# A change to a kernel

A Trainium2 kernel in raw Bass. Each change is traced through the code before it is run; then its result is given, and at the end why.

## The inputs

From the reference program:

~~~python
D_MODEL = 1024
BATCH = 1
SEQ = 256
DEPTH = 2
N_HEADS = 16
HEAD_DIM = D_MODEL // N_HEADS
N_MIXERS = 2
DILATED_GROUPS = ((128, 1), (512, 4), (2048, 16))
N_DIL_GROUPS = len(DILATED_GROUPS)
N_KV_HEADS = 4
Q_PER_KV = N_HEADS // N_KV_HEADS
Q_BLOCK = 128
GRID_W = 64
ROPE_THETA = 10000.0
D_FF = (7 * D_MODEL) // 2
N_EXPERTS = 8
TOP_K = 2
N_MOD = 6
EPS = 1e-6
NEG_INF = -1e30
kernel_name = 'hybrid_dilated_axial_moe_encoder'
_drawn_inputs = setup_inputs
def setup_inputs(seed: int = 0) -> dict:
    key = jax.random.key(seed)
    ks = jax.random.split(key, 18)
    f32 = jnp.float32
    D = D_MODEL
    def nrm(k, shape, fan_in):
        return jax.random.normal(k, shape, f32) * (fan_in ** -0.5)
    return {
        'x': jax.random.normal(ks[0], (BATCH, SEQ, D), f32),
        'c': jax.random.normal(ks[1], (BATCH, D), f32),
        'mod_w': nrm(ks[2], (DEPTH, D, N_MOD * D), D),
        'mod_b': 0.02 * jax.random.normal(ks[3], (DEPTH, N_MOD * D), f32),
        'norm_g': 1.0 + 0.02 * jax.random.normal(ks[4], (DEPTH, 4, D), f32),
        'l0_w_in': nrm(ks[5], (D, N_DIL_GROUPS * 3 * D), D),
        'l0_w_out': nrm(ks[6], (D, D), D),
        'l0_ffn_w_gate': nrm(ks[7], (D, D_FF), D),
        'l0_ffn_w_up': nrm(ks[8], (D, D_FF), D),
        'l0_ffn_w_down': nrm(ks[9], (D_FF, D), D_FF),
        'l1_w_in': nrm(ks[10], (D, D + 2 * N_KV_HEADS * HEAD_DIM), D),
        'l1_q_norm_g': 1.0 + 0.02 * jax.random.normal(ks[11], (HEAD_DIM,), f32),
        'l1_k_norm_g': 1.0 + 0.02 * jax.random.normal(ks[12], (HEAD_DIM,), f32),
        'l1_w_out': nrm(ks[13], (D, D), D),
        'l1_router_w': nrm(ks[14], (D, N_EXPERTS), D),
        'l1_exp_w_gate': nrm(ks[15], (N_EXPERTS, D, D_FF), D),
        'l1_exp_w_up': nrm(ks[16], (N_EXPERTS, D, D_FF), D),
        'l1_exp_w_down': nrm(ks[17], (N_EXPERTS, D_FF, D), D_FF),
    }
def setup_inputs(seed=0):
    import zlib
    import numpy as np
    out = dict(_drawn_inputs(seed))
    spreads = {}
    factors = {'l1_q_norm_g': 3.654, 'l1_k_norm_g': 3.653}
    for name, (base, spread) in spreads.items():
        noise = np.random.default_rng([zlib.crc32(name.encode()), seed]).standard_normal(out[name].shape)
        drawn = base * np.exp(spread * noise) if base else spread * noise
        out[name] = __import__('jax').numpy.asarray(drawn.astype(out[name].dtype))
    for name, factor in factors.items():
        out[name] = (out[name] * factor).astype(out[name].dtype)
    return out
~~~

## The kernel

This version passes the check below. Parts that the changes do not touch are left out, as marked.

~~~python
from contextlib import ExitStack
import numpy as np
import concourse.bass as bass
from concourse import mybir
F32 = mybir.dt.float32
F32R = mybir.dt.float32r
BF16 = mybir.dt.bfloat16
I32 = mybir.dt.int32
ALU = mybir.AluOpType
ACT = mybir.ActivationFunctionType
AX = mybir.AxisListType.X
DGE_RING = 3072
# ... lines 13 to 18 left out
P = 128
D = 1024
T = 256
NT = T // P
KC = D // P
NH = 16
DH = D // NH
# ... lines 26 to 29 left out
FF = 3584
NE = 8
NEXTRA = 3
NPASS = NE + NEXTRA
# ... lines 34 to 36 left out
BANK = 512
RAW = 6
SPL = 3
# ... lines 40 to 42 left out
N_QKV_HALF = NG * 3 * 2
M_WO0 = M_QKV + 2 * N_QKV_HALF
M_FFN = M_WO0 + 4
NHALF = FF // 256
M_IN1 = M_FFN + 3 * NHALF
N_IN1 = 6
V_FFN = 8
M_WO1 = M_IN1 + N_IN1
# ... lines 51 to 57 stand in the diff
    c = np.zeros((P, NCONST), np.float32)
    c[:, C_ID:C_ID + P] = np.eye(P)
    c[:, C_ONE:C_ONE + P] = 1.0
    c[:, C_UP:C_UP + P] = np.triu(np.ones((P, P)), 1)
    c[:, C_IOTA:C_IOTA + P] = np.arange(P)
    c[:, C_DESC:C_DESC + NE] = NE - np.arange(NE)
    c[:, C_EI:C_EI + NE] = np.arange(NE)
    q = DH // 4
    freq = (np.float32(10000.0) ** (-np.arange(q, dtype=np.float32) / q)).astype(np.float32)
    for tt in range(NT):
        t = tt * P + np.arange(P)
        for n, pos in enumerate((t // GRID_W, t % GRID_W)):
# ... lines 70 to 76 left out
        for g, dil in enumerate(DILATIONS):
# ... lines 78 to 81 left out
def slope(h):
    return float(np.exp2(np.float32(-8.0 * (h + 1) / NH)))
def build(nc, dram, out):
    ctx = ExitStack()
    with ctx:
        def sb(name, shape, dt=F32):
            return ctx.enter_context(nc.sbuf_tensor(name, shape, dt))
        def sem(name):
            return ctx.enter_context(nc.semaphore(name))
# ... lines 91 to 93 left out
        mraw = [sb(f"mraw{i}", [P, D]) for i in range(MRAW)]
# ... lines 95 to 134 left out
        hhi = sb("hhi", [P, BANK], F32R)
        hlo = sb("hlo", [P, BANK], F32R)
        yacc = arena[:, 4096:6144].rearrange("p (t c) -> p t c", t=NT)
        ye = arena[:, 6144:7168]
        xg = arena[:, 7168:8192].rearrange("p (k t) -> p k t", k=KC)
        Sel = arena[:, 8192:8448].rearrange("p (t s) -> p t s", t=NT)
        Sg = arena[:, 8448:8704].rearrange("p (t s) -> p t s", t=NT)
        SgT = arena[:, 8704:8960]
# ... lines 143 to 145 left out
        cur = sb("cur", [P, 8])
        warm = sb("warm", [P, 1])
        idf = sb("idf", [P, 16])
        ids = sb("ids", [1, 16], I32)
# ... lines 150 to 158 left out
        ident = cst[:, C_ID:C_ID + P]
        ones = cst[:, C_ONE:C_ONE + P]
        upper = cst[:, C_UP:C_UP + P]
        iota = cst[:, C_IOTA:C_IOTA + P]
        ps = ctx.enter_context(nc.psum_tensor("ps", [P, 8 * BANK], F32))
        def bank(b, a=0, z=BANK):
            return ps[:, b * BANK + a:b * BANK + z]
# ... lines 166 to 172 left out
        w_used = sem("w_used")
# ... lines 174 to 191 left out
        alo_done = sem("alo_done")
# ... lines 193 to 195 left out
        gb_done = sem("gb_done")
# ... lines 197 to 211 left out
        silu_done = sem("silu_done")
        h_ready = sem("h_ready")
        t_done = sem("t_done")
        hhi_done = sem("hhi_done")
        hlo_done = sem("hlo_done")
# ... lines 217 to 221 left out
        e_gate = sem("e_gate")
        counted = sem("counted")
        routed = sem("routed")
# ... lines 225 to 228 left out
        selT_e = sem("selT_e")
        gath = sem("gath")
        xg_done = sem("xg_done")
        ye_done = sem("ye_done")
        scat = sem("scat")
        y_add = sem("y_add")
# ... lines 235 to 249 left out
        def _(sp):
            def fetch(s, rr, src, dims):
                waits(sp, lo_done, s - RAW + 1 + 6 * rr)
                k, n = dims
                sp.dma_start(raw[s % RAW][:, :].rearrange("p (k n) -> p k n", k=k), src).then_inc(landed[s % RAW], 16)
            def columns(w, c0, n=256):
                return w[:, bass.ds(c0, n)].rearrange("(k p) c -> p k c", p=P)
            def rows_of(w, r0, n=256):
                return w[bass.ds(r0, n), :].rearrange("(k p) c -> p k c", p=P)
            w_in = dram["l0_w_in"]
            def qkv_group(half, g, rr):
                for n in range(3):
                    for c in range(2):
                        fetch(M_QKV + n * 2 + c, rr, columns(w_in, half * 512 + g * 3 * D + n * D + c * 256),
                              (KC, 256))
            sp.wait_ge(mod_used, 13)
            qkv_group(0, 0, 0)
            sp.dma_start(cst[:, C_DIST:NCONST], dram["consts"][:, C_DIST:NCONST]).then_inc(dist_landed, 16)
            with sp.Fori(1, NG) as g:
                qkv_group(0, g, g)
            with sp.Fori(0, NG) as g:
                qkv_group(1, g, g + NG)
            for k in range(4):
                fetch(M_WO0 + k, 0, rows_of(dram["l0_w_out"], 256 * k), (2, D))
            def gate_up(h, s, rr):
                fetch(s, rr, columns(dram["l0_ffn_w_gate"], h * 256), (KC, 256))
                fetch(s + 1, rr, columns(dram["l0_ffn_w_up"], h * 256), (KC, 256))
            def down(h, s, rr):
                fetch(s, rr, rows_of(dram["l0_ffn_w_down"], h * 256), (2, D))
            gate_up(0, M_FFN, 0)
            with sp.Fori(0, (NHALF - 2) // 2) as i:
                for k in range(2):
                    gate_up(2 * i + k + 1, M_FFN + 2 + 3 * k, i)
                    down(2 * i + k, M_FFN + 4 + 3 * k, i)
            gate_up(NHALF - 1, M_FFN + 3 * NHALF - 4, 0)
            down(NHALF - 2, M_FFN + 3 * NHALF - 2, 0)
            down(NHALF - 1, M_FFN + 3 * NHALF - 1, 0)
            for k in range(N_IN1):
                fetch(M_IN1 + k, 0, columns(dram["l1_w_in"], 256 * k), (KC, 256))
            for k in range(4):
                fetch(M_WO1 + k, 0, rows_of(dram["l1_w_out"], 256 * k), (2, D))
# ... lines 291 to 318 stand in the diff
        @block.gpsimd
        def _(pool):
            def fetch_vector(layer, v):
                for kc in range(KC):
                    waits(pool, mod_used, 48 * layer + 8 * v + kc - MRAW + 1)
                    src = dram["mod_w"][layer, kc * P:(kc + 1) * P, bass.ds(v * D, D)]
                    pool.dma_start(mraw[kc % MRAW][:, :], src).then_inc(mod_landed[kc % MRAW], 16)
            fetch_vector(0, 0)
            with pool.Fori(1, 6) as v:
                fetch_vector(0, v)
            with pool.Fori(0, 6) as v:
                fetch_vector(1, v)
        @block.scalar
        def _(act):
            def high(s, rr=0):
                act.wait_ge(landed[s % RAW], 16 * (s // RAW + 1) + 16 * rr)
                waits(act, w_used, s - SPL + 1 + 6 * rr)
                act.activation(whi[s % SPL][:, :], raw[s % RAW][:, :], ACT.Copy).then_inc(hi_done, 1)
            def squares(c, srcs, wait_for=None):
                act.activation(warm[:, :], ones[:, 0:1], ACT.Sqrt)
# ... lines 339 to 345 left out
            def modulated(k, split=True):
# ... lines 347 to 354 left out
                if split:
                    for q in range(4):
# ... lines 357 to 360 left out
                        act.activation(ahi[:, 2 * q:2 * q + 2, :], ht[:, 2 * q:2 * q + 2, :],
                                       ACT.Copy).then_inc(ahi_done, 1)
            def gate_row(k):
                act.wait_ge(gbp_done, k + 1)
                act.activation(gb[:, :], ps[:, 4 * BANK:6 * BANK], ACT.Copy).then_inc(gb_done, 1)
# ... lines 366 to 375 left out
            act.activation(ccol[:, :], vcol[:, 64:72], ACT.Silu).then_inc(c_act, 1)
# ... lines 377 to 381 left out
            with act.Fori(0, 2) as half:
                for k in range(N_QKV_HALF):
                    g, n, c = k // 6, k // 2 % 3, k % 2
                    act.wait_ge(w_used, k + 1 + N_QKV_HALF * half)
# ... lines 386 to 395 left out
                for t in range(20):
# ... lines 397 to 400 left out
                    if 2 <= t <= 17:
                        u = t - 2
                        act.wait_ge(pt_done, 16 * half + u + 1)
                        act.activation(PT[:, u % 2, 0:BANK], bank(4), ACT.Copy).then_inc(pte_a, 1)
                    if t >= 7 and t % 4 == 3:
                        jp = t // 4 - 1
                        act.wait_ge(pv_done, 16 * half + 4 * jp + 4)
                        act.activation(oT[:, bass.ds(half * 4 + jp, 1), :].rearrange("p a t -> p (a t)"),
                                       bank(6 + jp % 2, 0, T), ACT.Copy).then_inc(o_done, 1)
            def mixer_out(at, m, sub, pairs):
                for q in range(4):
                    act.wait_ge(o_done, pairs - 6 + 2 * q)
                    act.activation(ahi[:, 2 * q:2 * q + 2, :], oT[:, 2 * q:2 * q + 2, :],
                                   ACT.Copy).then_inc(ahi_done, 1)
# ... lines 415 to 427 left out
            def silu(f, used):
                act.wait_ge(w_used, used)
                waits(act, h_ready, f)
                act.activation(sgl, bank(4), ACT.Silu).then_inc(silu_done, 1)
            def hidden_high(f):
                act.wait_ge(t_done, f + 1)
                act.activation(hhi[:, :], bank(6), ACT.Copy).then_inc(hhi_done, 1)
# ... lines 435 to 453 left out
            for k in range(N_IN1):
                act.wait_ge(w_used, M_IN1 + k + 1)
# ... lines 456 to 459 left out
                act.activation(qkv[:, :, k * 256:k * 256 + 256], bank(k % 2).rearrange("p (t c) -> p t c", t=NT),
                               ACT.Copy).then_inc(in1_evac, 1)
                high(M_IN1 + k + SPL)
# ... lines 463 to 465 left out
            for q in range(6):
                act.wait_ge(pt_done, 32 + q + 1)
                src = bank(4 + q % 2)
                if q < 4:
                    ins = act.activation(QT1[:, 2 * q:2 * q + 2, :], src, ACT.Copy, scale=float(DH) ** -0.5)
                else:
                    ins = act.activation(KT1[:, 2 * q - 8:2 * q - 6, :], src, ACT.Copy)
                ins.then_inc(q1_evac, 1)
            for t in range(20):
# ... lines 475 to 480 left out
                                             accum_out=den[:, 2 * u + r:2 * u + r + 1])
                    ins.then_inc(e_done, 1)
                if t >= 5 and t % 2:
                    i = (t - 5) // 2
                    act.wait_ge(pv_done, 32 + 2 * i + 2)
                    act.activation(oT[:, i, :], bank(6 + i % 2, 0, T), ACT.Copy).then_inc(o_done, 1)
            mixer_out(4, M_WO1, 2, 16)
            before_channel(2)
# ... lines 489 to 530 stand in the diff
            def ready(s, rr=0):
                pe.wait_ge(lo_done, s + 1 + 6 * rr)
            def products(dst, stat, mov, start, stop):
                pe.matmul(dst, stat[0], mov[0], start=start, stop=False, skip_group_check=True)
                pe.matmul(dst, stat[0], mov[1], start=False, stop=False, skip_group_check=True)
                return pe.matmul(dst, stat[1], mov[0], start=False, stop=stop, skip_group_check=True)
            def act_T(kc, a, z):
                return ahi[:, kc, a:z], alo[:, kc, a:z]
            def weights(s, a, z):
                return whi[s % SPL][:, a:z], wlo[s % SPL][:, a:z]
            def tokens_by_columns(b, s, rr=0, stage=None):
                ready(s, rr)
                for tt in range(NT):
                    for kc in range(KC):
                        if stage is not None and tt == 0 and kc % 2 == 0:
                            pe.wait_ge(alo_done, 4 * stage + kc // 2 + 1)
                        ins = products(bank(b, tt * 256, tt * 256 + 256), act_T(kc, tt * P, tt * P + P),
                                       weights(s, kc * 256, kc * 256 + 256), kc == 0, kc == KC - 1)
                ins.then_inc(w_used, 1)
            def columns_by_tokens(b, s, rr=0, stage=None):
                ready(s, rr)
                for c in range(2):
                    for kc in range(KC):
                        if stage is not None and c == 0 and kc % 2 == 0:
                            pe.wait_ge(alo_done, 4 * stage + kc // 2 + 1)
                        ins = products(bank(b, c * T, c * T + T), weights(s, kc * 256 + c * P, kc * 256 + c * P + P),
                                       act_T(kc, 0, T), kc == 0, kc == KC - 1)
                ins.then_inc(w_used, 1)
# ... lines 559 to 577 left out
            def spread_gate(sub):
                pe.wait_ge(dg_done, sub + 1)
                for kc in range(KC):
                    ins = pe.matmul(ps[:, 4 * BANK + kc * P:4 * BANK + (kc + 1) * P], ones, dg[:, kc * P:(kc + 1) * P],
                                    start=True, stop=True)
                ins.then_inc(gbp_done, 1)
            pe.wait_ge(vectors, VECTORS)
            pe.transpose(bank(4, 0, 72), rows[0:72, 0, :], ident[0:72, 0:72])
            pe.transpose(bank(4, 128, 224), rows[0:96, 1, :], ident[0:96, 0:96]).then_inc(turned, 1)
# ... lines 587 to 644 left out
            def mixer_out(k, m, sub):
                for j in range(4):
                    pe.wait_ge(alo_done, 4 * k + j + 1)
# ... lines 648 to 659 left out
                    ins.then_inc(w_used, 1)
            mixer_out(1, M_WO0, 0)
            transpose_stream(1, lambda: pe.wait_ge(xn_done, 4))
            def open_banks(n):
                for b in range(n):
                    pe.matmul(bank(b), zb[:, 0:P], zb[:, :], start=True, stop=False, skip_group_check=True)
            def hidden_T(f, dense):
                pe.wait_ge(h_ready, f + 1)
                for fc in range(4):
                    at = (fc % 2 * 256 + fc // 2 * P) if dense else fc * P
                    ins = pe.transpose(bank(6, fc * P, fc * P + P), hsb[:, at:at + P], ident)
                ins.then_inc(t_done, 1)
            def down_tile(f, s, rr, fc0, dense, last=False):
                if fc0 == 0:
                    pe.wait_ge(hlo_done, f + 1)
                ready(s, rr)
                for tt in range(NT if dense else 1):
                    for n in range(2):
                        for k in range(2):
                            fc = (2 * k + tt) if dense else fc0 + k
                            ins = products(bank(2 * tt + n), (hhi[:, fc * P:fc * P + P], hlo[:, fc * P:fc * P + P]),
                                           weights(s, k * D + n * BANK, k * D + n * BANK + BANK), False, last and k == 1)
                    if dense and last and tt == 0:
                        ins.then_inc(first_out, 1)
                ins.then_inc(w_used, 1)
            def dense_step(f, s, rr, V=None):
                pe.wait_ge(silu_done, f)
# ... lines 687 to 731 left out
            for t in range(19):
# ... lines 733 to 745 left out
                if t >= 3:
# ... lines 747 to 750 left out
                    for r in range(2):
                        for tk in range(NT):
                            at = D + NKV * DH + i // 2 * DH
                            ins = pe.matmul(ps[64 * r:64 * r + DH, (6 + i % 2) * BANK + tt * P:
                                               (6 + i % 2) * BANK + tt * P + P],
# ... lines 756 to 759 left out
            def logits_part(q):
                for kc in (2 * q, 2 * q + 1):
                    for tt in range(NT):
                        ins = pe.matmul(bank(6 + tt, 0, NE), ht[:, kc, tt * P:tt * P + P], rw[:, kc, :],
                                        start=(kc == 0), stop=(kc == KC - 1))
# ... lines 765 to 771 left out
            mask = [rt[:, R["mask"] + tt * NE:R["mask"] + tt * NE + NE] for tt in range(NT)]
            for at, first, second in ((0, ones, ones), (NE, upper, None), (2 * NE, ones, upper)):
                pe.matmul(bank(5, at, at + NE), first, mask[0], start=True, stop=second is None)
                if second is not None:
                    ins = pe.matmul(bank(5, at, at + NE), second, mask[1], start=False, stop=True)
            ins.then_inc(counted, 1)
            def gather(p):
                pe.wait_ge(sel_done, p + 1)
                for kc in range(KC):
                    for tt in range(NT):
                        ins = pe.matmul(ps[:, 2 * BANK + kc * P:2 * BANK + (kc + 1) * P], xo[:, tt, kc * P:(kc + 1) * P],
                                        Sel[:, tt, :], start=(tt == 0), stop=(tt == 1))
                    if kc % 4 == 3:
                        ins.then_inc(gath, 1)
            def expert_tiles(b, s, rr):
                for k in range(2):
                    ready(s + k, rr)
                    for kk in range(4):
                        kc = 4 * k + kk
# ... lines 791 to 838 stand in the diff
                dve.wait_ge(hi_done, s + 1 + 6 * rr)
                waits(dve, w_used, s - SPL + 1 + 6 * rr)
                dve.tensor_tensor(wlo[s % SPL][:, :], raw[s % RAW][:, :], whi[s % SPL][:, :].bitcast(F32),
                                  ALU.subtract).then_inc(lo_done, 1)
            def mod_tile(V, kc):
                dve.wait_ge(mod_landed[kc % MRAW], 16 * (2 * V + kc // MRAW + 1))
                src, c = mraw[kc % MRAW][:, :], ccol[:, kc:kc + 1]
                if kc == 0:
                    waits(dve, colsum, V)
                    dve.tensor_scalar(acc[:, :], src, c, None, ALU.mult).then_inc(mod_used, 1)
                else:
                    dve.wait_ge(mod_used, 8 * V + kc)
                    dve.scalar_tensor_tensor(acc[:, :], src, c, acc[:, :], ALU.mult, ALU.add).then_inc(mod_used, 1)
            def mod_store(V, b=7):
                dve.wait_ge(colsum, V + 1)
                dve.tensor_tensor(mcol[:, bass.ds(V, 1), :].rearrange("p a k -> p (a k)"), bank(b, 0, KC),
                                  bcol[:, bass.ds(V * KC, KC)], ALU.add).then_inc(mcol_done, 1)
            def root(c):
                dve.wait_ge(sq_done, 2 * (c + 1))
                dve.tensor_scalar(rms[:, c, :], ss[:, c, :], 1.0 / D, EPS, ALU.mult, ALU.add).then_inc(rs_done, 1)
# ... lines 859 to 861 left out
            def modulation(k):
                dve.wait_ge(mcol_done, k // 2 * 6 + k % 2 * 3 + 2)
                dve.scalar_tensor_tensor(acol[:, k, :], scale_of(k), 1.0, norm_of(k, 0), ALU.add,
# ... lines 865 to 879 left out
            def low_stationary(k):
                for q in range(4):
                    dve.wait_ge(ahi_done, 4 * k + q + 1)
                    dve.tensor_tensor(alo[:, 2 * q:2 * q + 2, :], ht[:, 2 * q:2 * q + 2, :],
                                      ahi[:, 2 * q:2 * q + 2, :].bitcast(F32), ALU.subtract).then_inc(alo_done, 1)
            def diagonals(sub):
                dve.wait_ge(mcol_done, sub // 2 * 6 + sub % 2 * 3 + 3)
                dve.tensor_tensor(gcol[:, sub, :], gate_of(sub), norm_of(sub, 1), ALU.mult).then_inc(gcol_done, 1)
                dve.wait_ge(gcol_done, sub + 1)
                for kc in range(KC):
                    ins = dve.tensor_scalar(dg[:, kc * P:(kc + 1) * P], ident, gcol[:, sub, kc:kc + 1], None, ALU.mult)
                ins.then_inc(dg_done, 1)
            def residual(c, sub, ys):
                root(c)
                dve.wait_ge(gb_done, sub + 1)
# ... lines 895 to 897 left out
                for tt in range(NT):
                    dve.wait_ge(post_t, 2 * sub + tt + 1)
                    dve.tensor_tensor(xs[:, tt, :], xs[:, tt, :], xo[:, tt, :], ALU.add).then_inc(x_new, 1)
# ... lines 901 to 919 left out
            with dve.Fori(0, 2) as half:
# ... lines 921 to 932 left out
                for t in range(19):
                    if t < 16:
# ... lines 935 to 939 left out
                        dve.scalar_tensor_tensor(SB[:, u % 3, :], cst[:, at:at + NG * T], -slope(j),
                                                 ps[:, 2 * (u % 2) * BANK:2 * (u % 2) * BANK + NG * T],
                                                 ALU.mult, ALU.add).then_inc(sb_done, 1)
# ... lines 943 to 953 left out
                    if 2 <= t <= 17:
                        u = t - 2
                        dve.wait_ge(pt_done, 16 * half + u + 1)
                        dve.tensor_copy(PT[:, u % 2, BANK:NG * T], bank(5, 0, NG * T - BANK)).then_inc(pte_v, 1)
# ... lines 958 to 960 left out
            def mixer_out(k, m, c, sub):
                for q in range(4):
                    dve.wait_ge(ahi_done, 4 * k + q + 1)
                    dve.tensor_tensor(alo[:, 2 * q:2 * q + 2, :], oT[:, 2 * q:2 * q + 2, :],
                                      ahi[:, 2 * q:2 * q + 2, :].bitcast(F32), ALU.subtract).then_inc(alo_done, 1)
# ... lines 966 to 977 left out
            def hidden(f, used):
                dve.wait_ge(silu_done, f + 1)
                dve.wait_ge(w_used, used)
                dve.tensor_tensor(hsb, sgl, bank(5), ALU.mult).then_inc(h_ready, 1)
            def hidden_low(f):
                dve.wait_ge(hhi_done, f + 1)
                dve.tensor_tensor(hlo[:, :], bank(6), hhi[:, :].bitcast(F32), ALU.subtract).then_inc(hlo_done, 1)
# ... lines 985 to 1078 left out
            dve.memset(ye, 0.0).then_inc(ye_done, 1)
            dve.memset(SgT, 0.0).then_inc(selT_e, 1)
# ... lines 1081 to 1086 left out
            def slots(v):
                for tt in range(NT):
                    ins = dve.tensor_scalar(Sel[:, tt, :], iota, v[tt], None, ALU.is_equal)
                ins.then_inc(sel_done, 1)
            made = [0]
            def routing(ins):
                made[0] += 1
                ins.then_inc(route, 1)
                dve.wait_ge(route, made[0])
# ... lines 1096 to 1101 left out
            def over_tiles(v):
                return v.unsqueeze(1).broadcast_to([P, NT, NE])
            desc = cst[:, C_DESC:C_DESC + NE]
            dve.wait_ge(logits, 1)
            routing(dve.tensor_copy(r3("L"), ps[:, 6 * BANK:8 * BANK].rearrange("p (t c) -> p t c", t=NT)[:, :, 0:NE]))
            for src, mx, fx, oh in (("L", R_M1, R_F, "oh1"), ("l2", R_M2, R_F2, "oh2")):
                routing(dve.tensor_reduce(per_tile(mx), r3(src), AX, ALU.max))
                routing(dve.tensor_tensor(r3("eq"), r3(src), spread(per_tile(mx)), ALU.is_equal))
                routing(dve.tensor_tensor(r3("cand"), r3("eq"), over_tiles(desc), ALU.mult))
                routing(dve.tensor_reduce(per_tile(fx), r3("cand"), AX, ALU.max))
                routing(dve.tensor_tensor(r3(oh), over_tiles(desc), spread(per_tile(fx)), ALU.is_equal))
                if oh == "oh1":
                    routing(dve.scalar_tensor_tensor(rt[:, R["l2"]:R["l2"] + 16], rt[:, R["oh1"]:R["oh1"] + 16], -BIG,
                                                     rt[:, R["L"]:R["L"] + 16], ALU.mult, ALU.add))
            routing(dve.tensor_tensor(r3("mask"), r3("oh1"), r3("oh2"), ALU.add))
            assert made[0] == R_CHOSEN
            routing(dve.tensor_tensor(per_tile(R_D), per_tile(R_M2), per_tile(R_M1), ALU.subtract))
            assert made[0] == R_DIFF
            dve.wait_ge(counted, 1)
            routing(dve.scalar_tensor_tensor(rt[:, R["rank"]:R["rank"] + 16], bank(5, NE, 3 * NE), 1.0,
                                             rt[:, R["mask"]:R["mask"] + 16], ALU.add, ALU.mult))
            routing(dve.tensor_scalar(rt[:, R["rank"]:R["rank"] + 16], rt[:, R["rank"]:R["rank"] + 16], -1.0, None, ALU.add))
            slots([rt[:, R["rank"] + tt * NE:R["rank"] + tt * NE + 1] for tt in range(NT)])
            dve.wait_ge(e_gate, 1)
            routing(dve.tensor_scalar(per_tile(R_G2), per_tile(R_E), 1.0, None, ALU.add))
            routing(dve.reciprocal(per_tile(R_G1), per_tile(R_G2)))
            routing(dve.tensor_tensor(per_tile(R_G2), per_tile(R_E), per_tile(R_G1), ALU.mult))
            routing(dve.tensor_tensor(r3("gate"), r3("oh1"), spread(per_tile(R_G1)), ALU.mult))
            routing(dve.tensor_tensor(r3("gt2"), r3("oh2"), spread(per_tile(R_G2)), ALU.mult))
            routing(dve.tensor_tensor(r3("gate"), r3("gate"), r3("gt2"), ALU.add))
            ovf, cum = rt[:, R_OVF:R_OVF + NE], rt[:, R_CUM:R_CUM + NE]
            other = rt[:, R_CUM + NE:R_CUM + 2 * NE]
            routing(dve.tensor_scalar(ovf, bank(5, 0, NE), float(P), None, ALU.is_gt))
            a, b = ovf, cum
            for d in (1, 2, 4):
                routing(dve.tensor_copy(b, a))
# ... lines 1138 to 1144 stand in the diff
            routing(dve.memset(idf[:, NPASS:NPASS + 1], 0.0))
            routing(dve.tensor_copy(idf[:, 0:NE], cst[:, C_EI:C_EI + NE]))
            for name, at in (("rank", 0), ("gate", 2)):
                routing(dve.tensor_copy(tab[:, 0:NE, at:at + 2].rearrange("p e t -> p t e"), r3(name)))
            sel = rt[:, R["eq"]:R["eq"] + NE]
            for x in range(NEXTRA):
                routing(dve.scalar_tensor_tensor(sel, before, float(x), ovf, ALU.is_equal, ALU.mult))
                routing(dve.tensor_tensor(rt[:, R["cand"]:R["cand"] + NE], sel, cst[:, C_EI:C_EI + NE], ALU.mult))
                routing(dve.tensor_reduce(idf[:, NE + x:NE + x + 1], rt[:, R["cand"]:R["cand"] + NE], AX, ALU.add))
                for name, at in (("rank", 0), ("gate", 2)):
                    routing(dve.tensor_tensor(r3("tmp"), r3(name), over_tiles(sel), ALU.mult))
                    if at:
                        routing(dve.tensor_reduce(tab[:, NE + x, at:at + 2], r3("tmp"), AX, ALU.add))
                    else:
                        routing(dve.tensor_reduce(per_tile(R_F), r3("tmp"), AX, ALU.add))
# ... lines 1160 to 1209 stand in the diff
        "l1_exp_w_down"]
def kernel(**inputs):
    import concourse.bacc as bacc
    from concourse.bass_utils import run_bass_kernel_spmd
    nc = bacc.Bacc("TRN2", target_bir_lowering=False, num_devices=1, dynamic_dma_scratch_size=DGE_RING)
    arrays = {name: np.ascontiguousarray(inputs[name]) for name in _INS}
    arrays["consts"] = constants()
    dram = {name: nc.dram_tensor(name, a.shape, mybir.dt.from_np(a.dtype), kind="ExternalInput").ap()
            for name, a in arrays.items()}
    out = nc.dram_tensor("out", (1, T, D), F32, kind="ExternalOutput").ap()
# ... lines 1220 to 1222 left out
~~~

## The check

Each version is built for the chip and then run in the instruction-level simulator with its race detector on. The run must end, and the outputs must be finite and agree with the reference within bounds. A version can fail by a data race, a semaphore race, a deadlock, NaN or inf, wrong values, a read of memory that it has not written, or a refusal by the build. The simulator fills memory that was never written with NaN and refuses most reads of bytes that still belong to an earlier tile. The race detector takes semaphore waits and drains, with what follows from them, as order. Queue order serves between TensorE's matmuls and transposes, except in the row-tile case below; on another engine it does not order a compute instruction's write after an earlier compute instruction's read, whatever the distance. It also counts as data races, when nothing orders them, two engines on one PSUM bank and 32-partition quadrant, reads included; two matmuls from different row tiles of one tiling mode into one bank and quadrant; and two Pool instructions in which different Q7 cores both read or both write the same 16 partitions, the cores being counted from each operand's start partition. A wait on an engine's compute instruction covers its earlier compute instructions. Most reads of SBUF or PSUM bytes last written under another tensor's name are refused, padding included.

## Change 1, to the kernel above

~~~diff
--- before.py
+++ after.py
@@ -51,7 +51,8 @@
 M_MOE = M_WO1 + 4
 NF = FF // 512
 N_PASS = 6 * NF
-SCATTER_BANKS = (2, 3, 7, 5)
+SCATTER_BANKS = (2, 3)
+LAST = NPASS + 1
 C_ID, C_ONE, C_UP, C_IOTA, C_DESC, C_EI, C_COS, C_SIN, C_DIST = 0, 128, 256, 384, 512, 520, 528, 656, 784
 NCONST = C_DIST + NT * NG * T
 def constants():
@@ -291,28 +292,42 @@
             def expert_half(name, e, k, c0):
                 return dram[name][bass.ds(e, 1), 512 * k:512 * k + 512, bass.ds(c0, 512)].rearrange(
                     "a (k p) c -> p (a k) c", p=P)
-            def e_gate_up(e, i, s, rr):
-                for w, name in enumerate(("l1_exp_w_gate", "l1_exp_w_up")):
-                    for k in range(2):
-                        fetch(s + 2 * w + k, rr, expert_half(name, e, k, i * 512), (4, 512))
             def e_down(e, i, s, rr):
                 for k in range(2):
                     fetch(s + k, rr, dram["l1_exp_w_down"][bass.ds(e, 1), bass.ds(i * 512 + 256 * k, 256), :]
                           .rearrange("a (k p) c -> p (a k) c", p=P), (2, D))
-            def expert_pass(e, rr):
-                e_gate_up(e, 0, M_MOE, rr)
-                with sp.Fori(1, NF) as i:
-                    e_gate_up(e, i, M_MOE + 4, rr + i - 1)
-                    e_down(e, i - 1, M_MOE + 8, rr + i - 1)
-                e_down(e, NF - 1, M_MOE + N_PASS - 2, rr)
-            expert_pass(0, 0)
+            def e_gate(e, i, s, rr):
+                for k in range(2):
+                    fetch(s + k, rr, expert_half("l1_exp_w_gate", e, k, i * 512), (4, 512))
+            def e_up(e, i, s, rr):
+                for k in range(2):
+                    fetch(s + k, rr, expert_half("l1_exp_w_up", e, k, i * 512), (4, 512))
+            def expert_tiles(e, rr, following):
+                for i in range(1, NF):
+                    s = M_MOE + 4 + 6 * (i - 1)
+                    if i > 1:
+                        e_gate(e, i, s, rr)
+                    e_up(e, i, s + 2, rr)
+                    e_down(e, i - 1, s + 4, rr)
+                s = M_MOE + 4 + 6 * (NF - 1)
+                if following is None:
+                    e_down(e, NF - 1, s, rr)
+                else:
+                    e_gate(following, 0, s, rr)
+                    e_up(following, 0, s + 2, rr)
+                    e_down(e, NF - 1, s + 4, rr)
+                    e_gate(following, 1, s + 6, rr)
+            e_gate(0, 0, M_MOE, 0)
+            e_up(0, 0, M_MOE + 2, 0)
+            e_gate(0, 1, M_MOE + 4, 0)
             sp.wait_ge(routed, 1)
-            npass = sp.value_load(ids[0:1, NPASS + 1:NPASS + 2], min_val=NE, max_val=NPASS)
-            with sp.Fori(1, npass) as p:
+            last = sp.value_load(ids[0:1, LAST:LAST + 1], min_val=NE - 1, max_val=NPASS - 1)
+            with sp.Fori(0, last) as p:
                 e = sp.value_load(ids[0:1, bass.ds(p, 1)], min_val=0, max_val=NE - 1)
-                expert_pass(e, NF * p)
-            for k in range(SPL):
-                fetch(M_MOE + k, NF * npass, expert_half("l1_exp_w_gate", 0, 0, 0), (4, 512))
+                following = sp.value_load(ids[0:1, bass.ds(p + 1, 1)], min_val=0, max_val=NE - 1)
+                expert_tiles(e, NF * p, following)
+            e = sp.value_load(ids[0:1, bass.ds(last, 1)], min_val=0, max_val=NE - 1)
+            expert_tiles(e, NF * last, None)
             sp.wait_ge(x_new, 8)
             sp.dma_start(out.rearrange("b (t p) d -> p (b t) d", p=P), xs[:, :, :]).then_inc(stored, 16)
             sp.wait_ge(stored, 16)
@@ -489,42 +504,59 @@
             modulated(3, split=False)
             act.wait_ge(route, R_DIFF)
             act.activation(rt[:, R_E:R_E + 2], rt[:, R_D:R_D + 2], ACT.Exp).then_inc(e_gate, 1)
-            def gathered(p):
-                for kc in range(KC):
-                    if kc % 4 == 0:
-                        act.wait_ge(gath, 2 * p + kc // 4 + 1)
+            def gathered(p, half):
+                act.wait_ge(gath, 2 * p + half + 1)
+                for kc in range(4 * half, 4 * half + 4):
                     ins = act.activation(xg[:, kc, :], ps[:, 2 * BANK + kc * P:2 * BANK + (kc + 1) * P], ACT.Identity,
                                          bias=shift_of(3)[:, kc:kc + 1], scale=acol[:, 3, kc:kc + 1])
-                ins.then_inc(xg_done, 1)
+                if half:
+                    ins.then_inc(xg_done, 1)
             def gathered_high(p):
                 act.wait_ge(xg_done, p + 1)
                 act.activation(ahi[:, :, 0:P], xg, ACT.Copy).then_inc(ahi_done, 1)
-            def expert_step(f, s, rr, first):
+            def expert_step(f, s, rr, tiles, gather_next=None):
                 high(s + SPL, rr)
                 silu(f, s + 2 + 6 * rr)
                 high(s + 1 + SPL, rr)
-                if not first:
-                    hidden_high(f - 1)
-                for j in range(2, 4 if first else 6):
+                hidden_high(f - 1)
+                high(s + 2 + SPL, rr)
+                if gather_next is not None:
+                    gathered(gather_next, 1)
+                    act.wait_ge(w_used, s + 4 + 6 * rr)
+                    gathered_high(gather_next)
+                for j in range(3, tiles):
                     high(s + j + SPL, rr)
-            gathered(0)
+            def expert_pass(p, final):
+                f, rr = NHALF + NF * p, NF * p
+                for i in range(1, NF):
+                    tiles = 5 if final and i == NF - 1 else 6
+                    expert_step(f + i, M_MOE + 4 + 6 * (i - 1), rr, tiles,
+                                p + 1 if not final and i == NF - 1 else None)
+                    if not final and i == NF - 2:
+                        gathered(p + 1, 0)
+                if final:
+                    hidden_high(f + NF - 1)
+                    gate_row(3)
+                    act.wait_ge(w_used, M_MOE + N_PASS * (p + 1))
+                else:
+                    expert_step(f + NF, M_MOE + 4 + 6 * (NF - 1), rr, 6)
+                    act.wait_ge(w_used, M_MOE + 4 + N_PASS * (p + 1))
+                act.activation(ye, ps[:, 0:2 * BANK], ACT.Copy).then_inc(ye_done, 1)
+            for q in range(2):
+                gathered(0, q)
             gathered_high(0)
+            high(M_MOE + SPL)
+            silu(NHALF, M_MOE + 2)
+            for j in range(1, 4):
+                high(M_MOE + j + SPL)
             act.wait_ge(routed, 1)
-            npass = act.value_load(ids[0:1, NPASS + 1:NPASS + 2], min_val=NE, max_val=NPASS)
-            with act.Fori(0, npass) as p:
-                expert_step(NHALF + NF * p, M_MOE, NF * p, True)
-                gathered(p + 1)
-                with act.Fori(1, NF) as i:
-                    expert_step(NHALF + NF * p + i, M_MOE + 4, NF * p + i - 1, False)
-                hidden_high(NHALF + NF * p + NF - 1)
-                act.wait_ge(w_used, M_MOE + N_PASS * p + N_PASS - 4)
-                gathered_high(p + 1)
-                for j in range(2):
-                    high(M_MOE + N_PASS - 2 + j + SPL, NF * p)
-                act.wait_ge(w_used, M_MOE + N_PASS * (p + 1))
-                act.activation(ye, ps[:, 0:2 * BANK], ACT.Copy).then_inc(ye_done, 1)
-            gate_row(3)
-            act.wait_ge(y_add, 5 + 4 * npass)
+            last = act.value_load(ids[0:1, LAST:LAST + 1], min_val=NE - 1, max_val=NPASS - 1)
+            with act.Fori(0, last) as p:
+                act.activation(warm[:, :], ones[:, 0:1], ACT.Silu)
+                expert_pass(p, False)
+            act.activation(warm[:, :], ones[:, 0:1], ACT.Silu)
+            expert_pass(last, True)
+            act.wait_ge(y_add, 9 + 4 * last)
             squares(7, [yacc[:, tt, :] for tt in range(NT)])
         @block.tensor
         def _(pe):
@@ -791,48 +823,76 @@
                         ins = products(bank(b), act_T(kc, 0, P), weights(s + k, kk * BANK, kk * BANK + BANK),
                                        kc == 0, kc == KC - 1)
                     ins.then_inc(w_used, 1)
-            def scatter(p):
+            def scatter(p, tt):
                 pe.wait_ge(ye_done, p + 1)
                 pe.wait_ge(selT_e, p + 1)
-                for n in range(4):
-                    pe.matmul(bank(SCATTER_BANKS[n]), SgT[:, n // 2 * P:n // 2 * P + P],
-                              ye[:, n % 2 * BANK:n % 2 * BANK + BANK], start=True, stop=True).then_inc(scat, 1)
-            gather(0)
-            pe.wait_ge(routed, 1)
-            npass = pe.value_load(ids[0:1, NPASS + 1:NPASS + 2], min_val=NE, max_val=NPASS)
-            with pe.Fori(0, npass) as p:
-                rr = NF * p
-                f = NHALF + NF * p
-                pe.wait_ge(alo_done, 20 + p + 1)
-                pe.wait_ge(silu_done, f)
-                pe.wait_ge(selT_e, p + 1)
-                expert_tiles(4, M_MOE, rr)
-                pe.wait_ge(h_ready, f)
-                pe.wait_ge(y_add, 4 * p + 1)
-                expert_tiles(5, M_MOE + 2, rr)
-                gather(p + 1)
-                pe.wait_ge(ye_done, p + 1)
-                open_banks(2)
-                with pe.Fori(1, NF) as i:
-                    pe.wait_ge(silu_done, f + i)
-                    expert_tiles(4, M_MOE + 4, rr + i - 1)
-                    hidden_T(f + i - 1, False)
-                    expert_tiles(5, M_MOE + 6, rr + i - 1)
-                    down_tile(f + i - 1, M_MOE + 8, rr + i - 1, 0, False)
-                    down_tile(f + i - 1, M_MOE + 9, rr + i - 1, 2, False)
-                hidden_T(f + NF - 1, False)
-                scatter(p)
+                if tt:
+                    pe.wait_ge(y_add, 4 * p + 3)
+                for n in range(2):
+                    pe.matmul(bank(SCATTER_BANKS[n]), SgT[:, tt * P:tt * P + P],
+                              ye[:, n * BANK:n * BANK + BANK], start=True, stop=True).then_inc(scat, 1)
+            def turn_gates(p):
                 pe.wait_ge(sg_done, p + 1)
                 for tt in range(NT):
-                    ins = pe.transpose(bank(4, tt * P, tt * P + P), Sg[:, tt, :], ident)
+                    ins = pe.transpose(bank(7, tt * P, tt * P + P), Sg[:, tt, :], ident)
                 ins.then_inc(selT, 1)
-                down_tile(f + NF - 1, M_MOE + N_PASS - 2, rr, 0, False)
-                down_tile(f + NF - 1, M_MOE + N_PASS - 1, rr, 2, False, last=True)
-            pe.wait_ge(y_add, 4 * npass + 1)
-            pe.wait_ge(selT_e, npass + 1)
-            spread_gate(3)
-            pe.wait_ge(gb_done, 4)
-            scatter(npass)
+            def gates(f, s, rr):
+                pe.wait_ge(silu_done, f)
+                expert_tiles(4, s, rr)
+            def ups(f, s, rr):
+                pe.wait_ge(h_ready, f)
+                expert_tiles(5, s, rr)
+            def downs(f, s, rr, first, last):
+                pe.wait_ge(hlo_done, f + 1)
+                for k in range(2):
+                    ready(s + k, rr)
+                    for n in range(2):
+                        for kk in range(2):
+                            fc = 2 * k + kk
+                            ins = products(bank(n), (hhi[:, fc * P:fc * P + P], hlo[:, fc * P:fc * P + P]),
+                                           weights(s + k, kk * D + n * BANK, kk * D + n * BANK + BANK),
+                                           first and fc == 0, last and fc == 3)
+                    ins.then_inc(w_used, 1)
+            def expert_pass(p, final):
+                f, rr = NHALF + NF * p, NF * p
+                for i in range(1, NF):
+                    s = M_MOE + 4 + 6 * (i - 1)
+                    gates(f + i, s, rr)
+                    hidden_T(f + i - 1, False)
+                    if i in (1, 2):
+                        scatter(p, i - 1)
+                    if i == 4:
+                        turn_gates(p)
+                    if i == 5 and not final:
+                        pe.wait_ge(y_add, 4 * p + 5)
+                        gather(p + 1)
+                    ups(f + i, s + 2, rr)
+                    if i == 1:
+                        pe.wait_ge(ye_done, p + 1)
+                    downs(f + i - 1, s + 4, rr, i == 1, False)
+                s = M_MOE + 4 + 6 * (NF - 1)
+                if final:
+                    hidden_T(f + NF - 1, False)
+                    spread_gate(3)
+                    downs(f + NF - 1, s, rr, False, True)
+                else:
+                    pe.wait_ge(alo_done, 20 + p + 2)
+                    gates(f + NF, s, rr)
+                    hidden_T(f + NF - 1, False)
+                    ups(f + NF, s + 2, rr)
+                    downs(f + NF - 1, s + 4, rr, False, True)
+            gather(0)
+            pe.wait_ge(alo_done, 21)
+            gates(NHALF, M_MOE, 0)
+            ups(NHALF, M_MOE + 2, 0)
+            pe.wait_ge(routed, 1)
+            last = pe.value_load(ids[0:1, LAST:LAST + 1], min_val=NE - 1, max_val=NPASS - 1)
+            with pe.Fori(0, last) as p:
+                expert_pass(p, False)
+            expert_pass(last, True)
+            pe.wait_ge(y_add, 4 * last + 5)
+            for tt in range(NT):
+                scatter(last + 1, tt)
         @block.vector
         def _(dve):
             def low(s, rr=0):
@@ -1138,7 +1198,7 @@
                 routing(dve.tensor_tensor(b[:, d:NE], a[:, d:NE], a[:, 0:NE - d], ALU.add))
                 a, b = b, (other if b is cum else cum)
             total = a[:, NE - 1:NE]
-            routing(dve.tensor_scalar(idf[:, NPASS + 1:NPASS + 2], total, float(NE), None, ALU.add))
+            routing(dve.tensor_scalar(idf[:, LAST:LAST + 1], total, float(NE - 1), None, ALU.add))
             routing(dve.tensor_tensor(b, a, ovf, ALU.subtract))
             before = b
             routing(dve.memset(tab[:, :, :], -1.0))
@@ -1160,50 +1220,64 @@
                         routing(dve.tensor_scalar(tab[:, NE + x, 0:2], per_tile(R_F), -float(P), None, ALU.add))
             dve.tensor_copy(ids[0:1, 0:NPASS + 2], idf[0:1, 0:NPASS + 2]).then_inc(routed, 1)
             dve.wait_ge(routed, 1)
-            npass = dve.value_load(ids[0:1, NPASS + 1:NPASS + 2], min_val=NE, max_val=NPASS)
-            def add_scattered(p):
-                dve.wait_ge(y_add, 1 + 4 * p)
-                for n in range(4):
-                    dve.wait_ge(scat, 4 * p + n + 1)
-                    part = yacc[:, n // 2, n % 2 * BANK:n % 2 * BANK + BANK]
+            last = dve.value_load(ids[0:1, LAST:LAST + 1], min_val=NE - 1, max_val=NPASS - 1)
+            def add_scattered(p, tt):
+                dve.wait_ge(y_add, 1 + 4 * p + 2 * tt)
+                for n in range(2):
+                    dve.wait_ge(scat, 4 * p + 2 * tt + n + 1)
+                    part = yacc[:, tt, n * BANK:n * BANK + BANK]
                     dve.tensor_tensor(part, part, bank(SCATTER_BANKS[n]), ALU.add).then_inc(y_add, 1)
             def gathered_low(p):
                 dve.wait_ge(ahi_done, 20 + p + 1)
                 dve.tensor_tensor(alo[:, :, 0:P], xg, ahi[:, :, 0:P].bitcast(F32), ALU.subtract).then_inc(alo_done, 1)
-            gathered_low(0)
-            dve.memset(yacc, 0.0).then_inc(y_add, 1)
-            diagonals(3)
-            with dve.Fori(0, npass) as p:
-                rr = NF * p
-                f = NHALF + NF * p
+            def choose_slots(p, final):
                 dve.tensor_copy(cur[:, :], tab[:, bass.ds(p, 2), :].rearrange("p a c -> p (a c)")).then_inc(cur_done, 1)
                 dve.wait_ge(cur_done, p + 1)
                 for tt in range(NT):
                     ins = dve.tensor_scalar(Sg[:, tt, :], iota, cur[:, tt:tt + 1], cur[:, 2 + tt:3 + tt],
                                             ALU.is_equal, ALU.mult)
                 ins.then_inc(sg_done, 1)
-                slots([cur[:, 4 + tt:5 + tt] for tt in range(NT)])
-                for k in range(3):
-                    low(M_MOE + k + SPL, rr)
-                hidden(f, M_MOE + 4 + 6 * rr)
-                low(M_MOE + 3 + SPL, rr)
-                with dve.Fori(1, NF) as i:
-                    s, q = M_MOE + 4, rr + i - 1
-                    low(s + SPL, q)
-                    low(s + 1 + SPL, q)
-                    hidden_low(f + i - 1)
-                    low(s + 2 + SPL, q)
-                    hidden(f + i, s + 4 + 6 * q)
-                    for k in range(3, 6):
-                        low(s + k + SPL, q)
-                hidden_low(f + NF - 1)
+                if not final:
+                    slots([cur[:, 4 + tt:5 + tt] for tt in range(NT)])
+            def expert_step(f, s, rr, tiles, aside=None, gather_next=None):
+                low(s + SPL, rr)
+                low(s + 1 + SPL, rr)
+                hidden_low(f - 1)
+                low(s + 2 + SPL, rr)
+                if aside:
+                    aside()
+                hidden(f, s + 4 + 6 * rr)
+                if gather_next is not None:
+                    gathered_low(gather_next)
+                for j in range(3, tiles):
+                    low(s + j + SPL, rr)
+            def turned_gates(p):
                 dve.wait_ge(selT, p + 1)
-                dve.tensor_copy(SgT, bank(4, 0, NT * P)).then_inc(selT_e, 1)
-                gathered_low(p + 1)
-                add_scattered(p)
-                for k in range(2):
-                    low(M_MOE + N_PASS - 2 + k + SPL, rr)
-            add_scattered(npass)
+                dve.tensor_copy(SgT, bank(7, 0, NT * P)).then_inc(selT_e, 1)
+            def expert_pass(p, final):
+                f, rr = NHALF + NF * p, NF * p
+                aside = {1: lambda: add_scattered(p, 0), 2: lambda: add_scattered(p, 1),
+                         3: lambda: choose_slots(p, final), 5: lambda: turned_gates(p)}
+                for i in range(1, NF):
+                    tiles = 5 if final and i == NF - 1 else 6
+                    expert_step(f + i, M_MOE + 4 + 6 * (i - 1), rr, tiles, aside.get(i),
+                                p + 1 if not final and i == NF - 1 else None)
+                if final:
+                    hidden_low(f + NF - 1)
+                else:
+                    expert_step(f + NF, M_MOE + 4 + 6 * (NF - 1), rr, 6)
+            gathered_low(0)
+            dve.memset(yacc, 0.0).then_inc(y_add, 1)
+            diagonals(3)
+            low(M_MOE + SPL)
+            hidden(NHALF, M_MOE + 4)
+            for j in range(1, 4):
+                low(M_MOE + j + SPL)
+            with dve.Fori(0, last) as p:
+                expert_pass(p, False)
+            expert_pass(last, True)
+            for tt in range(NT):
+                add_scattered(last + 1, tt)
             residual(7, 3, [yacc[:, tt, :] for tt in range(NT)])
 _INS = ["x", "c", "mod_w", "mod_b", "norm_g", "l0_w_in", "l0_w_out", "l0_ffn_w_gate", "l0_ffn_w_up", "l0_ffn_w_down",
         "l1_w_in", "l1_q_norm_g", "l1_k_norm_g", "l1_w_out", "l1_router_w", "l1_exp_w_gate", "l1_exp_w_up",
~~~

### Trace

1. The hunks in order.
- Constants: `SCATTER_BANKS` shrinks to banks 2 and 3, and `LAST = NPASS + 1` = 12 names an `ids` column.
- SP: tiles stream as gate, up, down across pass borders. The loop runs 0..last-1, then a peeled last pass follows, and the three dummy fetches go.
- ACT: `gathered` is split in halves, and tile 0's gate/up work moves before `routed`. The passes are unrolled, a `warm` Silu is added, and `gate_row(3)` moves into the last pass.
- PE: scatter goes by token tile, gates are turned in bank 7, and `downs` opens banks 0 and 1 by its own start flag. Gather moves to i=5.
- DVE: the side work moves into steps 1, 2, 3 and 5. `idf[:, LAST]` gets total + 7.

2. Tile numbering, relative to M_MOE (NF=7, N_PASS=42). The preamble fetches 0,1 gate0, 2,3 up0 and 4,5 gate1. Step i=1 has s=4: up1 at 6,7 and down0 at 8,9. Step i=6 has s=34: gate 34,35, up 36,37, down5 38,39. A non-final tail has s=40: next gate 40,41, next up 42,43, down6 44,45, then gate1 46,47 = 4+42. The final tail is down6 at 40,41. 42 is a multiple of RAW=6 and SPL=3, so slots repeat and `16*rr` with rr=7p counts landings exactly.

3. ACT and DVE split order. Tiles 0 to 2 belong to the earlier look-ahead, whose lines are left out; the old code began at tile 3 as well. The preamble does 3, then 4, 5, 6. Step s=4 does 7 to 12, and s=10 starts at 13. Step s=34 ends at 42, or at 41 with `tiles = 5`. The tail s=40 does 43 to 48, and the next pass starts at 49. Nothing is split that was not fetched, so the dummy fetches are not missed.

4. Does the preamble hang? ACT's `high` of tile 6 waits for a fetch behind SP's `wait_ge(routed, 1)`. `routed` comes from DVE after routing, which needs only `logits`, `counted` and `e_gate`, all earlier than this ACT code. DVE's `low(M_MOE + SPL)` needs w_used of tile 0 from PE's `gates`, before PE's wait on `routed`. Then up tiles 2,3 free 5 and 6. No cycle.

5. PE now writes bank 5 in `ups(NHALF, ...)` before waiting on `routed`, while DVE reads `bank(5, 0, NE)` for `ovf` after `sel_done`. Can these meet? PE first executes `pe.wait_ge(alo_done, 21)`. The 21st increment is `gathered_low(0)`, placed after `dve.wait_ge(routed, 1)`. The five split stages give 20, so 21 cannot come early. The bank 5 reads are finished, and so are ACT's earlier reads, through `ahi_done` 21.

6. Banks 2 and 3. Gather(p) is read by ACT, which leads to `ahi_done`, to `alo_done` 21+p and to PE before the gates of that pass. Scatter(p,0) at i=1 is thus behind ACT's reads. Scatter(p,1) waits y_add 4p+3, that is 1+4p plus two adds. Gather(p+1) at i=5 waits 4p+5, all four adds. At p=0 the values are 1, 3, 5; at p=last 1+4last to 5+4last. The closing scatter waits `4 * last + 5` and its second half 4(last+1)+3. The total is 9+4last, which is what ACT awaits before `squares(7)`. The scat waits 4p+2tt+n+1 match two increments per tile.

7. Bank 7. PE turns Sg at i=4 after sg_done p+1 (DVE step 3). DVE copies at step 5 after selT p+1. The next turn needs the next `sg_done`, issued after DVE passed that copy, and a wait on the later DVE increment covers earlier ones. The logits read of bank 7 is before `routed`. SgT is overwritten at step 5, after selT, hence after scatter(p,1) at i=2. The new SgT serves scatter(p+1), whose `ye` comes from pass p: matching pair.

8. Banks 0 and 1. `first and fc == 0` puts start on the first product of each full bank (k=0, kk=0 for n=0 and n=1). By the Trainium skill's PSUM page, the first matmul of a group clears the bank's written bits and overwrites, and the later ones add. Each bank holds one group, so `open_banks(2)` is not needed. At i=1 `pe.wait_ge(ye_done, p + 1)` stands before that write, so ACT's copy into `ye` is done. ACT copies after w_used M_MOE+4+42(p+1), tiles through 45, or through 41 in the last pass. Its write of `ye` is also behind scatter(p,1).

9. Hidden path. `hidden_T(f+i-1)` writes bank 6 after `downs(f+i-2)` waited hlo_done f+i-1, so both readers are done. hsb is rewritten after w_used s+4, past that transpose. hhi is rewritten after t_done, past the former downs. Gates wait silu_done f+i for bank 4; ups wait h_ready f+i for bank 5. The same holds for i=7 in the tail.

10. ahi/alo/xg across a pass. At i=6 ACT waits w_used s+4 = 38, tiles through up 37, the last users of the old ahi, and then writes it. `gathered(p+1, 0)` writes xg after gath 2p+3, which PE reaches long after `alo_done` 21+p, so both readers of old xg are done. PE waits alo_done 22+p before the next gates. Cycle check: gathering needs gath 2p+4 from PE i=5, which needs sel_done p+2 from DVE step 3. PE's downs at 38,39 need splits of 38 and 39, both before ACT's gather stop. Nothing circular.

11. Pass border: PE of pass p+1 at i=1 needs `ye_done` p+2; ACT gives it after high 46 to 48, which need tiles 43 to 45 used, all PE work of pass p. Fine.

12. Last pass: `spread_gate(3)` writes banks 4 and 5 after hidden_T waited h_ready f+7, so hidden(f+6) and its silu are finished. `gate_row(3)` reads after gbp_done 4. Removing PE's gb_done wait is harmless because scatter no longer touches bank 5.

13. Tables and small buffers. last = total+7 lies within 7..10 as declared; `p + 1` reaches last at most, and `ds(last, 2)` on tab reaches row 11, as the old loop could. cur and Sel rewrites follow waits on later PE work that itself follows gather. `warm` writes repeat on ACT with hi_done, lo_done, w_used chains between passes. Its input `ones` was written long ago.

14. Weighing: the riskiest new access is bank 5 written before PE's `routed` wait, closed by `pe.wait_ge(alo_done, 21)`. Second is the reuse of banks 2 and 3, closed by the y_add waits. All counts match at first, middle and last trips. Residual risk lies in unseen buffer definitions and in register use of the unrolled code. The forecast is a pass.

Verdict before the run: it passes the check (chance of passing: 87 in 100).

### Result

The version passed the check.

## Why change 1 passed

A near version deadlocked:

~~~text
DeadlockException: Deadlock detected!
simulate(): machine quiescent with 14 timeline(s) still parked — deadlock:
  Core 0: PE waits for DVE, DVE waits for ACT, ACT waits for PE.
  The program has branches, so an instruction said to be still to come may never run.
  Core 0: PE is stuck at I-5856 (Matmult, kernel.py:831): y_add (Sem176) is 1 and must be >= 3. DVE I-8656 (TensorTensor, kernel.py:1228) would add 1, but comes 4 instructions after I-8650, where DVE is stuck; 11 more instructions would add to it.
[cut]
~~~

From that version to this one:

~~~diff
--- before.py
+++ after.py
@@ -522,4 +522,5 @@
                 high(s + 2 + SPL, rr)
                 if gather_next is not None:
+                    gathered(gather_next, 1)
                     act.wait_ge(w_used, s + 4 + 6 * rr)
                     gathered_high(gather_next)
@@ -532,6 +533,6 @@
                     expert_step(f + i, M_MOE + 4 + 6 * (i - 1), rr, tiles,
                                 p + 1 if not final and i == NF - 1 else None)
-                    if not final and i in (4, 5):
-                        gathered(p + 1, i - 4)
+                    if not final and i == NF - 2:
+                        gathered(p + 1, 0)
                 if final:
                     hidden_high(f + NF - 1)
@@ -861,7 +862,7 @@
                     if i in (1, 2):
                         scatter(p, i - 1)
-                    if i == 3:
+                    if i == 4:
                         turn_gates(p)
-                    if i == 4 and not final:
+                    if i == 5 and not final:
                         pe.wait_ge(y_add, 4 * p + 5)
                         gather(p + 1)
@@ -1256,6 +1257,6 @@
             def expert_pass(p, final):
                 f, rr = NHALF + NF * p, NF * p
-                aside = {1: lambda: choose_slots(p, final), 2: lambda: add_scattered(p, 0),
-                         3: lambda: add_scattered(p, 1), 5: lambda: turned_gates(p)}
+                aside = {1: lambda: add_scattered(p, 0), 2: lambda: add_scattered(p, 1),
+                         3: lambda: choose_slots(p, final), 5: lambda: turned_gates(p)}
                 for i in range(1, NF):
                     tiles = 5 if final and i == NF - 1 else 6
~~~

The easiest place to break is `scatter(p, 1)` at i=2. PE waits there for `y_add` 4p+3, before `ups`. Both additions that reach it must come from a DVE point that needs nothing PE issues later.

Here `aside` gives `add_scattered(p, 0)` to step 1. It follows the split of relative tile 9, which needs tile 6 used, the first up tile of i=1. PE issues that after `scatter(p, 0)`, which has no `y_add` wait. `y_add` then reaches 3 without any up tile of i=2.

The near version put this call in step 2, after `low(s + 2 + SPL, rr)`. With s=10 that is tile 15. Its split needs `w_used` through tile 12, the first up tile of i=2, which PE issues only after `scatter(p, 1)`. ACT's `high` of tile 15 has the same wait. The message agrees: PE waits for DVE, DVE for ACT, ACT for PE, with `y_add` at 1 and 3 required. DVE I-8650 is likely that `low`.

The later turn of gates at i=4 fits `choose_slots` in step 3; left at i=3 it would close a similar cycle (not run). The deciding rule comes from the code: each engine executes its waits in order. The message confirms the cycle.

On a chip. No chip run of this version is shown, and a pass in the simulator leaves that open.

The trace in hindsight. The forecast was right. Step 6 came closest: it recounted the `y_add` thresholds 1, 3 and 5 correctly but did not place the DVE additions against `low(s + 2 + SPL, rr)`, which is what decides between pass and deadlock. Step 10 did that kind of cycle check for the gather, and step 4 for the preamble, both soundly. The final step named the bank 5 write as riskiest; `pe.wait_ge(alo_done, 21)` does close it, yet the near run broke elsewhere. Step 5's total of five earlier split stages and step 13's room for row 11 of `tab` rest partly on left-out lines; the pass supports both.

To carry over. When side work is moved into a software-pipelined step shared by several engines, check that everything ahead of it on its own engine can finish before the instruction that waits for it, down to the tile whose release each split needs; matching semaphore totals do not show this.
